# A change to a kernel

A Trainium2 kernel in Tile. Each change is traced through the code before it is run; then its result is given, and at the end why.

## The inputs

From the reference program:

~~~python
D_MODEL = 1024
BATCH = 1
SEQ = 256
DEPTH = 2
GRID_W = 64
CTX_LEN = 256
NA_HEADS = 8
HEAD_DIM = 64
NA_WIDTH = NA_HEADS * HEAD_DIM
WIN_H_MAX = 8
WIN_W = 16
QBLK_W = 16
KBLK_W = QBLK_W + WIN_W
ROPE_THETA = 100.0
HY_WIDTH = 512
HY_ORDER = 2
HY_SHORT = 3
HY_BANDS = 16
HY_EMB = 1 + 2 * HY_BANDS
HY_FILTER_HIDDEN = 64
HY_SIN_FREQ = 1.0
HY_MAX_DECAY = math.log(1e-2) / 0.3
HY_MIN_DECAY = math.log(1e-2) / 1.5
N_BRANCH = 2
IN_COLS = 3 * NA_WIDTH + (HY_ORDER + 1) * HY_WIDTH + N_BRANCH * D_MODEL
N_GROUPS = 4
EXPERTS_PER_GROUP = 8
N_EXPERTS = N_GROUPS * EXPERTS_PER_GROUP
TOP_K = 2
D_EXPERT = 256
EPS = 1e-6
F32 = jnp.float32
kernel_name = 'hybrid_natten_hyena_hmoe_block'
_drawn_inputs = setup_inputs
def setup_inputs(seed: int = 0) -> dict:
    key = jax.random.key(seed)
    ks = list(jax.random.split(key, 40))
    cnt = [0]
    def nrm(shape, scale):
        k = ks[cnt[0]]
        cnt[0] += 1
        return scale * jax.random.normal(k, shape, F32)
    D = D_MODEL
    G, E, F = N_GROUPS, EXPERTS_PER_GROUP, D_EXPERT
    return {
        'x': nrm((BATCH, SEQ, D), 1.0),
        'c': nrm((BATCH, D), 1.0),
        'ctx': nrm((BATCH, CTX_LEN, D), 1.0),
        'c_ctx': nrm((D,), 1.0),
        'ada_w': nrm((DEPTH, D, 6 * D), 0.5 * D ** -0.5),
        'ada_b': nrm((DEPTH, 6 * D), 0.02),
        'norm_mix': 1.0 + nrm((DEPTH, D), 0.05),
        'norm_ffn': 1.0 + nrm((DEPTH, D), 0.05),
        'w_in': nrm((DEPTH, D, IN_COLS), D ** -0.5),
        'q_norm': 1.0 + nrm((DEPTH, HEAD_DIM), 0.05),
        'k_norm': 1.0 + nrm((DEPTH, HEAD_DIM), 0.05),
        'rpb': nrm((DEPTH, NA_HEADS, 2 * WIN_H_MAX - 1, 2 * WIN_W - 1), 0.1),
        'short_w': nrm((DEPTH, HY_SHORT, (HY_ORDER + 1) * HY_WIDTH), 0.5),
        'short_b': nrm((DEPTH, (HY_ORDER + 1) * HY_WIDTH), 0.02),
        'flt_w1': nrm((DEPTH, HY_EMB, HY_FILTER_HIDDEN), HY_EMB ** -0.5),
        'flt_b1': nrm((DEPTH, HY_FILTER_HIDDEN), 0.1),
        'flt_w2': nrm((DEPTH, HY_FILTER_HIDDEN, HY_FILTER_HIDDEN), HY_FILTER_HIDDEN ** -0.5),
        'flt_b2': nrm((DEPTH, HY_FILTER_HIDDEN), 0.1),
        'flt_w3': nrm((DEPTH, HY_FILTER_HIDDEN, 2 * HY_ORDER * HY_WIDTH), HY_FILTER_HIDDEN ** -0.5),
        'hy_skip': nrm((DEPTH, HY_ORDER, HY_WIDTH), 1.0),
        'w_br_a': nrm((DEPTH, NA_WIDTH, D), NA_WIDTH ** -0.5),
        'w_br_b': nrm((DEPTH, HY_WIDTH, D), HY_WIDTH ** -0.5),
        'w_out': nrm((DEPTH, D, D), D ** -0.5),
        'w_group': nrm((DEPTH, D, G), D ** -0.5),
        'b_group': nrm((DEPTH, G), 0.01),
        'w_router': nrm((DEPTH, D, G * E), D ** -0.5),
        'b_router': nrm((DEPTH, G * E), 0.01),
        'moe_w1': nrm((DEPTH, G, E, D, F), D ** -0.5),
        'moe_w3': nrm((DEPTH, G, E, D, F), D ** -0.5),
        'moe_w2': nrm((DEPTH, G, E, F, D), F ** -0.5),
    }
def setup_inputs(seed=0):
    import zlib
    import numpy as np
    out = dict(_drawn_inputs(seed))
    spreads = {}
    factors = {'q_norm': 8.0,
     'k_norm': 8.0,
     'rpb': 23.03,
     'short_b': 6.476,
     'flt_b1': 5.444,
     'flt_b2': 4.581,
     'b_group': 7.448,
     'b_router': 5.667}
    for name, (base, spread) in spreads.items():
        noise = np.random.default_rng([zlib.crc32(name.encode()), seed]).standard_normal(out[name].shape)
        drawn = base * np.exp(spread * noise) if base else spread * noise
        out[name] = jnp.asarray(drawn.astype(out[name].dtype))
    for name, factor in factors.items():
        out[name] = (out[name] * factor).astype(out[name].dtype)
    return out
~~~

## The kernel

This version passes the check below. Parts that the changes do not touch are left out, as marked.

~~~python
import math
from contextlib import ExitStack
import numpy as np
import concourse.bass as bass
import concourse.tile as tile
from concourse import mybir
from concourse.bass import ds
F32 = mybir.dt.float32
F32R = mybir.dt.float32r
BF16 = mybir.dt.bfloat16
I32 = mybir.dt.int32
AF = mybir.ActivationFunctionType
ALU = mybir.AluOpType
AX = mybir.AxisListType
P = 128
D = 1024
KC = 8
NH = 8
NEG = -1.0e30
EPS = 1e-6
CAP = 64
NEXP = 32
MAXROUND = 8
# ... lines 24 to 27 left out
    rows, cols = pos // 64, pos % 64
# ... lines 29 to 38 left out
def _split_host(a):
    a = np.asarray(a, np.float64).astype(np.float32)
    u = a.view(np.uint32).astype(np.uint64)
    hi = ((u + 0x7FF + ((u >> 12) & 1)) & 0xFFFFF000).astype(np.uint32).view(np.float32)
    lo = (a - hi).astype(np.float32)
    return hi, lo
def _constants():
# ... lines 46 to 57 left out
    L = 256
# ... lines 59 to 66 left out
    tt = (t.astype(np.float32) / np.float32(255)).astype(np.float32)
# ... lines 68 to 141 left out
class Prog:
    def __init__(self, ctx, tc, a, out, dbg=None, stop=None):
        self.tc, self.nc, self.a, self.out, self.dbg, self.stop = tc, tc.nc, a, out, dbg or {}, stop
        nc = self.nc
        self.sp = ctx.enter_context(tc.tile_pool(name="slots", bufs=1))
        self.tp = ctx.enter_context(tc.tile_pool(name="tmp", bufs=1))
        self.cp = ctx.enter_context(tc.tile_pool(name="cst", bufs=1))
        self.pp = ctx.enter_context(tc.tile_pool(name="ps", bufs=1, space=bass.MemoryType.PSUM))
        self.dp = ctx.enter_context(tc.tile_pool(name="dr", bufs=1, space=bass.MemoryType.DRAM))
        self.n = 0
        self.pi = {}
        self.banks = dict(A=[0, 1, 2, 3], B=[4, 5], C=[6], D=[7], G=[0, 1], F=[2, 3], Q=[2, 6], W=[3, 4, 5], X=[7, 2])
    def nm(self, s):
        self.n += 1
        return f"{s}_{self.n}"
    def S(self, k, shape, dt=F32, name="s"):
        return self.sp.tile(shape, dt, tag=f"s{k}", name=self.nm(name))
    def T4(self, shape, dt=F32, name="t4"):
        return self.tp.tile(shape, dt, tag="t4", bufs=2, name=self.nm(name))
    def T2(self, shape, dt=F32, name="t2"):
        return self.tp.tile(shape, dt, tag="t2", bufs=4, name=self.nm(name))
    def TH(self, shape, dt=F32, name="th"):
        return self.tp.tile(shape, dt, tag="th", bufs=2, name=self.nm(name))
    def M2(self, shape, dt=F32, name="m2"):
        return self.tp.tile(shape, dt, tag="m2", bufs=2, name=self.nm(name))
    def st(self, shape, tag, bufs=2, dt=F32):
        return self.cp.tile(shape, dt, tag=tag, bufs=bufs, name=self.nm(tag))
    def ps(self, tag, shape=None, dt=F32):
        banks = self.banks[tag]
        k = banks[self.pi.get(tag, 0) % len(banks)]
        self.pi[tag] = self.pi.get(tag, 0) + 1
        return self.pp.tile(shape or [P, 512], dt, tag=f"p{k}", name=self.nm("p" + tag))
    def load(self, k, ap, shape, name="w", dt=F32):
        t = self.S(k, [P, 2048], dt, name)
        self.nc.sync.dma_start(t, ap)
        if len(shape) == 3:
            return t.rearrange("p (a b) -> p a b", a=shape[1])
        if len(shape) == 4:
            return t.rearrange("p (a b c) -> p a b c", a=shape[1], b=shape[2])
        return t
    def tt(self, out, a, b, op, eng=None):
        (eng or self.nc.vector).tensor_tensor(out=out, in0=a, in1=b, op=op)
    def act(self, out, in_, func=AF.Copy, **kw):
        self.nc.scalar.activation(out, in_, func, **kw)
    def split(self, hi, lo, src, eng=None, act_hi=True):
        if act_hi:
            self.act(hi, src)
        else:
            self.nc.vector.tensor_copy(hi, src)
        self.tt(lo, src, hi.bitcast(F32), ALU.subtract, eng)
    def wsplit(self, hi, lo, src):
        with self.tc.high_priority():
            self.split(hi, lo, src)
    def mm3(self, out, l, r, start, stop):
        (lh, ll), (rh, rl) = l, r
        self.nc.tensor.matmul(out, lh, rh, start=start, stop=False)
        self.nc.tensor.matmul(out, lh, rl, start=False, stop=False)
        self.nc.tensor.matmul(out, ll, rh, start=False, stop=stop)
    def rsq(self, out, in_, n, shape):
        nc = self.nc
        t = self.st(shape, "rsq", 2)
        nc.vector.tensor_scalar(out=t, in0=in_, scalar1=1.0 / n, scalar2=EPS, op0=ALU.mult, op1=ALU.add)
        nc.gpsimd.tensor_tensor(out=out, in0=t, in1=self.mh[:, : shape[1]], op=ALU.pow)
    def tap(self, name, ap, idx=None):
        if name in self.dbg:
            d = self.dbg[name]
            self.nc.sync.dma_start(d if idx is None else d[idx], ap)
    def build(self):
        nc, a = self.nc, self.a
        self.filter_hidden()
        cst = self.cp.tile([P, 592], F32, name="cst")
# ... lines 213 to 216 left out
        self.ones = cst[:, 128:256]
# ... lines 218 to 221 left out
        self.sums = [self.dp.tile([2 * n * P, D], F32, name=f"ybuf{n}") for n in (4, 2)]
        self.rows = [self.dp.tile([n * P, D], F32, name=f"h2d{n}") for n in (4, 2)]
        self.mh = self.cp.tile([P, 32], F32, name="mh")
        nc.vector.memset(self.mh, -0.5)
        self.ub = self.cp.tile([P, 256], BF16, name="ub")
        nc.vector.tensor_copy(self.ub[:, 0:P], cst[:, 128:256])
        nc.vector.tensor_copy(self.ub[:, P : 2 * P], up)
        self.idr = self.cp.tile([P, P], F32R, name="idr")
        nc.vector.tensor_copy(self.idr, cst[:, 0:128])
        self.cc = self.cp.tile([P, KC, 32], F32, tag="cc", name="cc")
        nc.sync.dma_start(self.cc, a["cc"].rearrange("p (k m) -> p k m", k=KC))
        self.act(self.cc, self.cc, AF.Silu)
        self.e0 = self.cp.tile([P, 32], F32, name="e0")
        nc.vector.memset(self.e0, 0.0)
        nc.vector.memset(self.e0[:, 0:1], 1.0)
        self.modd = self.dp.tile([2, 4, 2, D], F32, name="modd")
        self.CM = [self.cp.tile([P, 2, 2, KC], F32, name=f"CM{l}") for l in range(2)]
        self.AB = [self.cp.tile([P, 2, 2, KC], F32, name=f"AB{l}") for l in range(2)]
        self.nmix = self.cp.tile([P, 2, KC], F32, name="nmix")
# ... lines 241 to 262 left out
            self.ada_ps = self.ps("D")
# ... lines 264 to 280 left out
        for half in range(2):
# ... lines 282 to 289 left out
            self.ada_ps = self.ps("D")
# ... lines 291 to 294 left out
    def ada_finish(self, l, g):
# ... lines 296 to 299 left out
            pt = self.ps("D", [P, 4, P])
# ... lines 301 to 308 left out
        else:
# ... lines 310 to 314 left out
            pt = self.ps("D", [P, 4, P])
# ... lines 316 to 321 left out
            for j in range(4):
                pidx = 2 * (g - 1) + j // 2
                nc.sync.dma_start(self.modd[l, pidx, :, (j % 2) * 512 : (j % 2) * 512 + 512], md[32 * j : 32 * j + 2, :])
    def early_win(self):
        ws = [self.load((16, 18)[c], self.a["win"][1, 6 + c], [P, KC, 256], "win") for c in range(2)]
        parts = []
        for n in range(2):
            wsp = self.S((12, 11)[n], [P, 2, KC, P], F32R, name="wsp")
            self.split(wsp[:, 0], wsp[:, 1], ws[n // 2][:, :, n % 2 * P : n % 2 * P + P])
            parts.append(wsp)
        return ws, parts
    def bcast(self, l, pidx, k, ns):
        t = self.T4([P, 1, D], name="bc") if k is None else self.S(k, [P, 2, D], name="bc")
        for s in range(ns):
            self.nc.sync.dma_start(t[:, s, :], self.modd[l, pidx, s : s + 1, :].partition_broadcast(P)[:, 0, :])
        return t
    def layer(self, l):
        nc, a = self.nc, self.a
        full = l == 0
        nt = 4 if full else 2
        ns = nt // 2
        nw = nt * P
        prm = self.st([P, 176], "prm", 1)
        nc.sync.dma_start(prm, a["prm"][l])
        wslots = [4, 5, 6]
        early = [] if full else list(self.early[1])
        wi, wsi = [0], [0]
        wss = [7, 8, 9]
        def wslot():
            wi[0] += 1
            return wslots[(wi[0] - 1) % len(wslots)]
        aring, ai = [6, 7, 8, 9, 12, 4, 5], [0]
        def aslot():
            ai[0] += 1
            return aring[(ai[0] - 1) % len(aring)]
        def wsslot():
            wsi[0] += 1
            return wss[(wsi[0] - 1) % len(wss)]
# ... lines 360 to 363 left out
        def hpart(kc, t0, t1):
            if full:
                return hT[kc // 4][:, kc % 4, t0:t1], hT[2 + kc // 4][:, kc % 4, t0:t1]
            s, t0, t1 = t0 // 256, t0 % 256, (t1 - 1) % 256 + 1
            return hT[2 * s][:, kc, t0:t1], hT[2 * s + 1][:, kc, t0:t1]
# ... lines 369 to 405 left out
        def proj_T(w, mt):
            if early:
                wsp = early.pop(0)
            else:
                wsp = self.S(wsslot(), [P, 2, KC, P], F32R, name="wsp")
                (self.wsplit if full or wsi[0] > 6 else self.split)(wsp[:, 0], wsp[:, 1], w[:, :, mt * P : mt * P + P])
            pt = self.ps("A", [P, nw])
            for kc in range(KC):
                self.mm3(pt, (wsp[:, 0, kc, :], wsp[:, 1, kc, :]), hpart(kc, 0, nw), kc == 0, kc == KC - 1)
            return pt
# ... lines 416 to 428 left out
        def by_parity(m, u):
            tr = self.ps("A", [P, nt, P])
            uq = u.rearrange("p (s q r) -> p s r q", s=ns, r=2)
            for i in range(nt):
                nc.tensor.transpose(tr[:, i, :], uq[:, i // 2, i % 2, :], self.ident)
            cs = slice((m % 4) * P, (m % 4) * P + P)
            if m < 4:
                for s in range(ns):
                    self.split(vS[s][:, 0, :, cs], vS[s][:, 1, :, cs], tr[:, 2 * s : 2 * s + 2, :])
            else:
                self.act(x1[:, :, cs], tr)
# ... lines 440 to 506 left out
        def load_H(o):
            t = self.S(14 if full else 16, [P, 2, 2, 512], name="H")
            nc.sync.dma_start(t, self.Hd[l, o].rearrange("p (x j c) -> p x j c", x=2, j=2))
            return t
        def conv_freq(zin, H):
# ... lines 512 to 514 left out
            for j in range(2):
                Z = []
# ... lines 517 to 539 left out
        H = load_H(0)
# ... lines 541 to 553 left out
        H = load_H(1)
# ... lines 555 to 572 left out
        for _ in qkv_steps:
# ... lines 574 to 598 left out
        def to_T(src, dst_ap):
            pt = self.ps("D", [P, 4, P])
            for b in range(4):
                nc.tensor.transpose(pt[:, b, :], src[:, b * P : b * P + P], self.ident)
            self.act(dst_ap, pt)
# ... lines 604 to 645 left out
        if full:
            zero = self.S(9, [P, D], name="zero")
            nc.gpsimd.memset(zero, 0.0)
            for n in range(2):
                for i in range((8, 4)[n]):
                    nc.sync.dma_start(self.sums[n][i * P : i * P + P, :], zero)
        def softmax_T(sc, qt, h, win, PT):
            pr = self.T2([P, 512] if win else [P, 256], name="pr")
            nk = 512 if win else 256
# ... lines 655 to 677 left out
            pt = self.ps("D", [P, 4, P])
# ... lines 679 to 682 left out
        def heads(win):
            for pair in range(4):
                pv = self.ps("C", [P, 256])
                PT = [self.T4([P, 4 if win else 2, 256], name="PT") for _ in range(2)]
# ... lines 687 to 760 left out
        V = nc.vector
# ... lines 762 to 771 left out
        lg = lg.rearrange("p (i n) -> p i n", i=nt)
        bb = bb.rearrange("p (s n) -> p s n", s=ns)
        for s in range(ns):
            self.tt(wrs[:, s], wr, self.CM[l][:, 1, s, :].unsqueeze(2).to_broadcast([P, KC, 36]), ALU.mult)
            pb = self.ps("C", [P, 36])
            for kc in range(KC):
                nc.tensor.matmul(pb, self.ones, wrs[:, s, kc, :], start=kc == 0, stop=kc == KC - 1)
            self.tt(bb[:, s], pb, rt[:, 288:324], ALU.add)
            self.tt(wrs[:, s], wr, self.CM[l][:, 0, s, :].unsqueeze(2).to_broadcast([P, KC, 36]), ALU.mult)
        g1b = self.bcast(l, 0, 16 if full else None, ns)
        if full:
            xm = self.load_x(14, 15)
        else:
            xm = self.xres
        ssq = [self.st([P, 2], "ss", 4) for i in range(nt)]
        for half in range(2):
            hs = slice(half * 512, half * 512 + 512)
            def mms(i, k, wsp):
                for kk in range(2):
                    yh, yl = yy(2 * k + kk)
                    self.mm3(pts[i], (yh[:, i * P : i * P + P], yl[:, i * P : i * P + P]),
                             (wsp[:, 0, kk, :], wsp[:, 1, kk, :]), 2 * k + kk == 0, 2 * k + kk == 7)
            if half:
                wslots[:], wss[:] = [4, 5], [7, 8, 9, 6]
# ... lines 796 to 805 left out
            for i in range(nt):
                for k in range(4 if half else 0):
                    mms(i, k, wsps[k])
                x_ = xm[i // 2][:, i % 2, hs]
                xg = self.T2([P, 512], name="xg")
                self.tt(xg, pts[i], g1b[:, i // 2, hs], ALU.mult)
                self.tt(x_, x_, xg, ALU.add)
                pt = self.ps("B", [P, 4, P])
                for k4 in range(4):
                    nc.tensor.transpose(pt[:, k4, :], x_[:, k4 * P : k4 * P + P], self.ident)
                xt = self.T2([P, 4, P], name="xmT")
                self.act(xt, pt)
# ... lines 818 to 820 left out
                if half:
                    self.tt(lg[:, i, :], lg[:, i, :], pl, ALU.add)
                else:
                    V.tensor_copy(lg[:, i, :], pl)
                self.act(xg, x_, AF.Square, accum_out=ssq[i][:, half : half + 1])
        for i in range(nt):
            self.tap("xm", xm[i // 2][:, i % 2, :], (l, i))
        if self.stop == f"merge{l}":
            return
        self.moe(l, nt, ns, xm, ssq, rtr, lg, bb)
    def load_x(self, *slots):
        xs = []
        for j, k in enumerate(slots):
            t = self.S(k, [P, 2, D], name="x")
            for i in range(2):
                self.nc.sync.dma_start(t[:, i, :], self.a["xt"][2 * j + i])
            xs.append(t)
        return xs
    def load_ft(self, k):
        ft = self.S(k, [P, 2, 2, 4, P], F32R, name="ft")
        self.nc.gpsimd.dma_start(ft, self.a["fmain"].rearrange("p (x r k q) -> p x r k q", x=2, r=2, k=4))
        return ft
    def sin_reduced(self, dst, src):
        nc = self.nc
        t = self.T2([P, 256], name="sr")
        c1, c2 = 6.28125, 2.0 * math.pi - 6.28125
        nc.vector.tensor_scalar(out=t, in0=src, scalar1=1.0 / (2.0 * math.pi), scalar2=12582912.0, op0=ALU.mult, op1=ALU.add)
        nc.vector.tensor_scalar(out=t, in0=t, scalar1=-12582912.0, scalar2=None, op0=ALU.add)
        nc.vector.scalar_tensor_tensor(out=src, in0=t, scalar=-c1, in1=src, op0=ALU.mult, op1=ALU.add)
        nc.vector.scalar_tensor_tensor(out=src, in0=t, scalar=-c2, in1=src, op0=ALU.mult, op1=ALU.add)
        nc.vector.tensor_scalar(out=src, in0=src, scalar1=math.pi, scalar2=-math.pi, op0=ALU.min, op1=ALU.max)
        self.act(dst, src, AF.Sin)
    def filter_hidden(self):
        nc, a = self.nc, self.a
        self.Hd = self.dp.tile([2, 2, P, 2048], F32, name="Hd")
        self.rn = [self.cp.tile([P, 2, 4], F32, name=f"rn{l}") for l in range(2)]
# ... lines 857 to 874 left out
    def filter_load(self, sw3, sdc, sft):
        nc, a = self.nc, self.a
        w3 = self.S(sw3, [P, 2, 1024], name="w3")
        skb = []
        nc.sync.dma_start(w3[:, 0, :], a["flt"][0, :, 258:1282])
        dcy = self.load(sdc, a["dcy"], [P, 2, 2, 512], "dcy")
        ft = self.load_ft(sft)
        nc.sync.dma_start(w3[:, 1, :], a["flt"][1, :, 258:1282])
        self.fin = w3, dcy, ft, skb
        self.skip_load(0)
    def skip_load(self, l):
        skb = self.T4([P, D], name="skb")
        self.nc.sync.dma_start(skb, self.a["skip"][l].partition_broadcast(P)[:, 0, :])
        self.fin[3].append(skb)
    def filter(self, l, o, sdd, kH, pA, pB, pC):
# ... lines 890 to 924 left out
        H = self.S(kH, [P, 2, 2, 512], name="H")
# ... lines 926 to 933 left out
                else:
                    self.act(H[:, 1, j, :], pz)
        nc.sync.dma_start(self.Hd[l, o], H.rearrange("p x j c -> p (x j c)"))
    def moe(self, l, nt, ns, xm, ssq, rtr, lg, bb):
        nc, a = self.nc, self.a
        full = l == 0
        sy0, sy1 = (17, 18) if full else (10, 13)
        if full:
            sc2b = self.bcast(l, 2, sy0, ns)
            sh2b = self.bcast(l, 1, sy1, ns)
        else:
            b2 = self.S(sy0, [P, 2, D], name="bc")
            for s in range(2):
                nc.sync.dma_start(b2[:, s, :], self.modd[l, 2 - s, 0:1, :].partition_broadcast(P)[:, 0, :])
            sc2b, sh2b = b2[:, 0:1, :], b2[:, 1:2, :]
        rss = []
        for i in range(nt):
            self.tt(ssq[i][:, 0:1], ssq[i][:, 0:1], ssq[i][:, 1:2], ALU.add)
            rs = self.st([P, 1], "rs", 4)
            self.rsq(rs, ssq[i][:, 0:1], D, [P, 1])
            rss.append(rs)
            nc.vector.scalar_tensor_tensor(out=lg[:, i, :], in0=lg[:, i, :], scalar=rs, in1=bb[:, i // 2, :],
                                           op0=ALU.mult, op1=ALU.add)
        V = nc.vector
        B3 = [P, nt, 4]
        iot = self.iota
        gl = lg[:, 0:nt, 0:4]
        el = lg[:, 0:nt, 4:36]
        scr = rtr[:, 0:1200] if full else rtr[:, 256:1000]
        off = [0]
        def st3(w, tag):
            o_ = off[0]
            off[0] += nt * w
            return scr[:, o_ : o_ + nt * w].rearrange("p (i w) -> p i w", i=nt)
        def first_max(src, w, tag):
            mx = st3(1, "m" + tag)
            V.tensor_reduce(out=mx, in_=src, axis=AX.X, op=ALU.max)
            oh = st3(w, "o" + tag)
            self.tt(oh, src, mx.to_broadcast([P, nt, w]), ALU.is_equal)
            rv = st3(w, "r" + tag)
            self.tt(rv, oh, self.rev[:, 0:w].unsqueeze(1).to_broadcast([P, nt, w]), ALU.mult)
            m2 = st3(1, "n" + tag)
            V.tensor_reduce(out=m2, in_=rv, axis=AX.X, op=ALU.max)
            self.tt(oh, rv, m2.to_broadcast([P, nt, w]), ALU.is_equal)
            return oh, mx
        rev = scr[:, 1168:1200] if full else scr[:, 712:744]
        V.tensor_scalar(out=rev, in0=iot[:, 0:32], scalar1=-1.0, scalar2=64.0, op0=ALU.mult, op1=ALU.add)
# ... lines 981 to 983 left out
        V.tensor_scalar(out=pen, in0=goh, scalar1=-NEG, scalar2=NEG, op0=ALU.mult, op1=ALU.add)
# ... lines 985 to 988 left out
        V.scalar_tensor_tensor(out=em, in0=o1, scalar=2.0 * NEG, in1=em, op0=ALU.mult, op1=ALU.add)
        o2, m2 = first_max(em, 32, "b")
        sel = st3(32, "sel")
        selb = self.cp.tile([P, 4, 32], BF16, tag="selb", bufs=1, name=self.nm("selb"))
# ... lines 993 to 1005 left out
                nc.tensor.matmul(pq[:, i, :], up_b if j == i else ones_b, selb[:, j, :], start=j == 0, stop=j == i)
        V.scalar_tensor_tensor(out=pos[:, 0:nt, :], in0=pq, scalar=1.0, in1=sel, op0=ALU.add, op1=ALU.mult)
        hd2 = self.rows[l]
        for i in range(nt):
            x_, sc_ = xm[i // 2][:, i % 2, :], sc2b[:, i // 2, :]
            h2 = sc_ if full and i == 1 else self.T4([P, D], name="h2")
            if i < nt - 1:
                V.scalar_tensor_tensor(out=h2, in0=x_, scalar=rss[i], in1=sc_, op0=ALU.mult, op1=ALU.mult)
            else:
                self.act(h2, x_, scale=rss[i])
                self.tt(h2, h2, sc_, ALU.mult, nc.gpsimd)
            self.tt(h2, h2, sh2b[:, i // 2, :], ALU.add, nc.gpsimd)
            nc.scalar.dma_start(hd2[i * P : i * P + P, :], h2)
        V.tensor_scalar(out=wv[:, :, :, 2], in0=o2, scalar1=float(nt * P), scalar2=None, op0=ALU.mult)
        ybuf = self.sums[l]
        BIG = float(1 << 20)
        xgs = (2, 3) if full else (12, 10)
        xts = (1, 17) if full else (1, 0)
        def onehot(q):
            pq = self.T2([P, nt, 4, CAP], BF16, name="pq")
            self.tt(pq, pos[:, 0:nt, 4 * q : 4 * q + 4].unsqueeze(3).to_broadcast([P, nt, 4, CAP]),
                    iot.unsqueeze(1).unsqueeze(1).to_broadcast([P, nt, 4, CAP]), ALU.is_equal)
            return pq.rearrange("p i e s -> p i (e s)")
        def learn(q, pqf, v0, v1):
            ip = self.ps("C", [P, 2, v1 - v0])
            for j in range(2):
                for e in range(2):
                    x = 2 * j + e
                    for i in range(nt):
                        nc.tensor.matmul(ip[64 * e : 64 * e + 64, j, :], pqf[:, i, CAP * x : CAP * x + CAP],
                                         wv[:, i, 4 * q + x, v0:v1], start=i == 0, stop=i == nt - 1)
            return ip
        def index(z, ip):
            w4 = self.st([P, 3, 2], "w4", 4)
            V.tensor_reduce(out=w4[:, 0], in_=ip[:, :, 0:2], axis=AX.X, op=ALU.add)
            V.tensor_reduce(out=w4[:, 1], in_=ip[:, :, 0:3], axis=AX.X, op=ALU.add)
            V.tensor_scalar(out=w4[:, 2], in0=w4[:, 0], scalar1=0.0, scalar2=BIG, op0=ALU.is_equal, op1=ALU.mult)
            gi = self.st([P, 2, 2], "gi", 8, I32)
            V.scalar_tensor_tensor(out=gi, in0=w4[:, 0:2], scalar=-1.0, in1=w4[:, 2].unsqueeze(1).to_broadcast([P, 2, 2]),
                                   op0=ALU.add, op1=ALU.add)
            z.update(w4=w4, gi=gi)
        def weights(z, ip):
            z["cw"] = self.st([P, 2], "cws", 6)
            V.tensor_reduce(out=z["cw"], in_=ip, axis=AX.X, op=ALU.add)
        def pull(q, z):
            z["xg"] = xg = self.S(xgs[q % 2], [P, 2, D], name="xg")
            if q < 2:
                nc.gpsimd.memset(xg, 0.0)
            for j in range(2):
                nc.gpsimd.indirect_dma_start(out=xg[:, j, :], out_offset=None, in_=hd2[:, :],
                                             in_offset=bass.IndirectOffsetOnAxis(ap=z["gi"][:, 0, j : j + 1], axis=0),
                                             bounds_check=nt * P - 1, oob_is_err=False)
        quads, first = [{}, {}], []
        for q in range(2):
            first.append(onehot(q))
# ... lines 1061 to 1066 left out
        V.tensor_reduce(out=gp, in_=ge, axis=AX.X, op=ALU.add)
# ... lines 1068 to 1072 left out
        V.tensor_scalar(out=dn, in0=ex, scalar1=1.0, scalar2=None, op0=ALU.add)
# ... lines 1074 to 1091 left out
        posd = self.dp.tile([P, nt, NEXP], F32, name=self.nm("posd"))
        cwd = self.dp.tile([P, nt, NEXP], F32, name=self.nm("cwd"))
        nc.sync.dma_start(posd, pos[:, 0:nt, :])
        nc.sync.dma_start(cwd, cw)
        pc = self.ps("C", [P, 32])
        for i in range(nt):
            nc.tensor.matmul(pc, ones_b, selb[:, i, :], start=i == 0, stop=i == nt - 1)
        mxc = self.st([P, 1], "mxc", 1)
        V.tensor_reduce(out=mxc, in_=pc, axis=AX.X, op=ALU.max)
        mi = self.cp.tile([P, 1], I32, tag="mi", bufs=1, name=self.nm("mi"))
        V.tensor_scalar(out=mxc, in0=mxc, scalar1=-1.0, scalar2=None, op0=ALU.add)
        V.tensor_copy(mi, mxc)
        V.tensor_scalar(out=mi, in0=mi, scalar1=6, scalar2=None, op0=ALU.arith_shift_right)
        g2 = self.bcast(l, 3, 0, ns) if full else None
        def prepare(q):
            quads.append({})
            ip = learn(q, onehot(q), 0, 6)
            index(quads[q], ip)
            weights(quads[q], ip[:, :, 3:6])
        def turn(q):
            z = quads[q]
            xT = self.S(xts[q % 2], [P, KC, 256], name="xT")
            for j in range(2):
                for kp in range(2):
                    px = self.ps("G", [P, 4, P])
                    for k4 in range(4):
                        kc = 4 * kp + k4
                        nc.tensor.transpose(px[:, k4, :], z["xg"][:, j, kc * P : kc * P + P], self.ident)
                    self.act(xT[:, 4 * kp : 4 * kp + 4, j * P : j * P + P], px)
            z["xT"] = xT
        def spread(q):
            z = quads[q]
            z["PT"] = []
            for j in range(2):
                d = self.st([P, 2 * nt], "dt", 2)
                V.tensor_scalar(out=d, in0=self.cst[:, 576 : 576 + 2 * nt], scalar1=-1.0, scalar2=z["w4"][:, 0, j : j + 1],
                                op0=ALU.mult, op1=ALU.add)
                t = self.T2([P, 4, P], F32R, name="PT")
                self.tt(t.rearrange("p i (b s) -> p (i b) s", b=2)[:, 0 : 2 * nt, :], d.unsqueeze(2).to_broadcast([P, 2 * nt, CAP]),
                        iot.unsqueeze(1).to_broadcast([P, 2 * nt, CAP]), ALU.is_equal)
                z["PT"].append(t)
        def scatter(Y, gi, j):
            nc.gpsimd.indirect_dma_start(out=ybuf[:, :], out_offset=bass.IndirectOffsetOnAxis(ap=gi[:, 1, j : j + 1], axis=0),
                                         in_=Y, in_offset=None, bounds_check=2 * nt * P - 1, oob_is_err=False)
        def collect():
            nonlocal g2
            if not full:
                g2 = self.bcast(l, 3, 20, ns)
            yr = self.S(21, [P, 2, D], name="yr") if full else None
            for i in range(nt):
                yt = [self.T4([P, D], name="yt") for _ in range(2)] if i % 2 or not full else [yr[:, 0, :], yr[:, 1, :]]
                for k in range(2):
                    nc.gpsimd.dma_start(yt[k], ybuf[(k * nt + i) * P : (k * nt + i) * P + P, :])
                ya, x_ = yt[0], xm[i // 2][:, i % 2, :]
                self.tt(ya, ya, yt[1], ALU.add, nc.gpsimd)
                self.tt(ya, ya, g2[:, i // 2, :], ALU.mult)
                self.tt(x_, x_, ya, ALU.add)
        ssn = [self.st([P, 2], "ss", 4) for _ in range(nt if full else 0)]
        rsn = [self.st([P, 1], "rs", 4) for _ in range(nt if full else 0)]
        def residual(i, half, y, q=8):
            hs = slice(half * 512, half * 512 + 512)
            x_, g_ = xm[i // 2][:, i % 2, hs], g2[:, i // 2, hs]
            if not full:
                ya = self.M2([P, 512], name="xg")
                self.tt(ya, y, g_, ALU.mult)
                self.tt(x_, x_, ya, ALU.add)
                return
            if i > 1 and (q == 7 or y is None):
                if not rest:
                    rest.append(self.S(21, [P, 2, D], name="rest"))
                ya = rest[0][:, i % 2, hs]
            else:
                ya = (self.T4 if half else self.M2)([P, 512], name="xg")
            if y is not None:
                self.tt(ya, y, g_, ALU.mult)
            if q != 7 or i < 2:
                self.tt(x_, x_, ya, ALU.add)
            if q > 6 and (i < 2 or y is None):
                self.act(ya, x_, AF.Square, accum_out=ssn[i][:, half : half + 1])
                if half:
                    self.tt(ssn[i][:, 0:1], ssn[i][:, 0:1], ssn[i][:, 1:2], ALU.add)
                    self.rsq(rsn[i], ssn[i][:, 0:1], D, [P, 1])
        rest = []
        rounds = nc.values_load(mi[0:1, 0:1], min_val=0, max_val=nt * P // CAP - 1)
        prepare(2)
        self.first_round(l, nt, quads, (prepare, pull, turn, spread, scatter, collect, residual), (xgs, xts))
        with self.tc.If(rounds > 0), self.tc.For_i(0, rounds * NEXP, 1) as iv:
            self.overflow(l, nt, iv, posd, cwd, hd2, residual, (17, 18, 20) if full else (7, 9, 15))
        if not full:
            for i in range(nt):
                for hs in (slice(0, 512), slice(512, D)):
                    nc.sync.dma_start(self.out[0, i * P : i * P + P, hs], xm[0][:, i, hs])
        self.xres, self.rsn = xm, rsn
        self.residual = residual
    def hidden(self, pa, cws):
        nc = self.nc
        sl = self.TH([P, 256], name="sl")
        self.act(sl, pa[:, 0:256], AF.Silu)
        hd = self.TH([P, 256], name="hd")
        nc.vector.scalar_tensor_tensor(out=hd, in0=sl, scalar=cws, in1=pa[:, 256:512], op0=ALU.mult, op1=ALU.mult)
        ptt = self.ps("X", [P, 2, P])
        for fc in range(2):
            nc.tensor.transpose(ptt[:, fc, :], hd[:, fc * P : fc * P + P], self.ident)
        hdT = self.M2([P, 2, P], name="hdT")
        self.act(hdT, ptt)
        return hdT
    def first_round(self, l, nt, quads, parts, ys):
        nc, a = self.nc, self.a
        prepare, pull, turn, spread, scatter, collect, residual = parts
        full = l == 0
        wt, done, ri = {}, set(), [0]
        if full:
            order = [(e + d, k) for e in range(0, NEXP, 2) for k in range(3) for d in range(2)]
            ring = [10, 11, 12, 13, 19, 20, 4, 5, 6, 7, 8, 9, 16, 18]
        else:
            order = [(e, k) for e in range(NEXP) for k in range(3)]
            order[84:] = [(e, k) for e in range(28, 32) for k in range(2)] + [(e, 2) for e in range(28, 32)]
            ring = [15, 18, 11, 13, 16, 21, 2, 3, 17, 19, 4, 5, 6, 7, 8, 9]
        nr = len(ring)
        def fetch():
            while ri[0] < 96 and (ri[0] < nr or order[ri[0] - nr] in done):
                (e, k), s = order[ri[0]], ring[ri[0] % nr]
                ri[0] += 1
                if full or ri[0] < 95:
                    wt[(e, k)] = self.load(s, a["wexp"][l, e, k], [P, 4, 512] if k < 2 else [P, 2, D], "we")
                    continue
                wt[(e, k)] = self.S(s, [P, 2, D], name="we")
                for half in range(2 if ri[0] == 96 else 0):
                    for x in (e - 1, e):
                        hs = slice(half * 512, half * 512 + 512)
                        nc.sync.dma_start(wt[(x, k)][:, :, hs], a["wexp"][l, x, k].rearrange("p (f n) -> p f n", f=2)[:, :, hs])
        def w13(p, xT, fill):
            pa = self.ps("W")
            j = p % 2
            for kc in range(KC):
                for e in range(2):
                    cs = slice((2 * j + e) * CAP, (2 * j + e) * CAP + CAP)
                    nc.tensor.matmul(pa[64 * e : 64 * e + 64, :], xT[:, kc, cs], wt[(2 * p + e, kc // 4)][:, kc % 4, :],
                                     start=kc == 0, stop=kc == KC - 1)
                if kc % 4 == 3:
                    done.update([(2 * p, kc // 4), (2 * p + 1, kc // 4)])
                    fetch()
                if fill:
                    fill.pop(0)()
            return pa
        def w2(p, hdT, out):
            def unit(half):
                py = self.ps("W")
                hs = slice(half * 512, half * 512 + 512)
                for fc in range(2):
                    for e in range(2):
                        nc.tensor.matmul(py[64 * e : 64 * e + 64, :], hdT[:, fc, 64 * e : 64 * e + 64],
                                         wt[(2 * p + e, 2)][:, fc, hs], start=fc == 0, stop=fc == 1)
                out(half, hs, py)
                if half:
                    done.update([(2 * p, 2), (2 * p + 1, 2)])
                    fetch()
            return [lambda: unit(0), lambda: unit(1)]
        def to_rows(gi, j):
            Y = self.T4([P, D], name="Y")
            def out(half, hs, py):
                self.act(Y[:, hs], py)
                if half:
                    scatter(Y, gi, j)
            return out
        def to_parts(Y):
            return lambda half, hs, py: self.split(Y[:, 0, hs], Y[:, 1, hs], py)
        def combine(q):
            Ys, PT = quads[q]["Y"], quads[q]["PT"]
            order = [(i, half) for i in range(nt) for half in range(2)]
            if not full:
                order = [(i, half) for half in range(2) for i in range(nt)]
            def unit(m, i, half):
                pc = self.ps("G" if q == 6 or m % 4 > 1 else "Q")
                hs = slice(half * 512, half * 512 + 512)
                n = 0
                for j in range(2):
                    for x in range(2):
                        nc.tensor.matmul(pc, PT[j][:, i, :], Ys[j][:, x, hs], start=n == 0, stop=n == 3)
                        n += 1
                residual(i, half, pc, q)
            return [lambda x=x: unit(*x) for x in [(n, *o) for n, o in enumerate(order)]]
        fetch()
        turn(0)
        fill = []
        for q in range(8):
            z = quads[q]
            z["Y"], outs = [], []
            for j in range(2):
                if q < 6:
                    outs.append(to_rows(z["gi"], j))
            if q < 6:
                pull(q + 2, quads[q + 2])
            if q < 5:
                prepare(q + 3)
            elif q > 5:
                spread(q)
            hdT = self.hidden(w13(2 * q, z["xT"], fill), z["cw"][:, 0:1])
            if q > 5:
                z["Y"].append(self.S(ys[0][q % 2], [P, 2, D], F32R, name="Y"))
                outs.append(to_parts(z["Y"][0]))
            fill = w2(2 * q, hdT, outs[0])
            if q == 6:
                collect()
            if q == 7:
                last = combine(6)
                fill += last[:6]
            hdT = self.hidden(w13(2 * q + 1, z["xT"], fill), z["cw"][:, 1:2])
            if q > 5:
                z["Y"].append(self.S(ys[1][q % 2], [P, 2, D], F32R, name="Y"))
                outs.append(to_parts(z["Y"][1]))
            fill = w2(2 * q + 1, hdT, outs[1])
            if q < 7:
                turn(q + 1)
            elif full:
                self.early = self.early_win()
        for u in fill + last[6:] + combine(7):
            u()
    def overflow(self, l, nt, iv, posd, cwd, hd2, add, slots):
        nc, a, V = self.nc, self.a, self.nc.vector
        e = iv % NEXP
        r = iv // NEXP + 1
        sc3 = self.S(slots[0], [P, 128], name="ov")
        pe, va, io = sc3[:, 0:4], sc3[:, 8:16].rearrange("p (i v) -> p i v", v=2), sc3[:, 64 : 64 + CAP]
        nc.sync.dma_start(pe[:, 0:nt].unsqueeze(2), posd[:, :, ds(e, 1)])
        nc.sync.dma_start(va[:, 0:nt, 1:2], cwd[:, :, ds(e, 1)])
        nc.sync.dma_start(io, a["iotr"][ds(r, 1), :, :].rearrange("e p i -> p (e i)"))
# ... lines 1319 to 1321 left out
        PT = self.S(slots[1], [CAP, 4, P], F32R, name="oPT")
        pp_ = self.ps("D", [CAP, 4, P], F32R)
# ... lines 1324 to 1333 left out
        V.tensor_scalar(out=cs[:, 2:3], in0=cs[:, 0:1], scalar1=0.0, scalar2=float(1 << 20), op0=ALU.is_equal, op1=ALU.mult)
        V.scalar_tensor_tensor(out=cs[:, 2:3], in0=cs[:, 0:1], scalar=-1.0, in1=cs[:, 2:3], op0=ALU.add, op1=ALU.add)
# ... lines 1336 to 1356 left out
        V.scalar_tensor_tensor(out=hd, in0=sl, scalar=cs[:, 1:2], in1=pa[:, 256:512], op0=ALU.mult, op1=ALU.mult)
        ptt = self.ps("D", [P, 2, CAP])
# ... lines 1359 to 1362 left out
        for half in range(2):
# ... lines 1364 to 1377 left out
def body(tc, aps, out, dbg=None, stop=None):
    with ExitStack() as ctx:
        Prog(ctx, tc, aps, out, dbg, stop).build()
def kernel(**inputs):
# ... lines 1382 to 1386 left out
    for name, arr in arrays.items():
        feed[f"in_{name}_dram"] = arr
        aps[name] = nc.dram_tensor(f"in_{name}_dram", arr.shape, mybir.dt.from_np(arr.dtype), kind="ExternalInput").ap()
    out = nc.dram_tensor("out_0_dram", (1, 256, D), F32, kind="ExternalOutput").ap()
# ... lines 1391 to 1395 left out
~~~

## The check

Each version is built for the chip and then run in the instruction-level simulator with its race detector on. The run must end, and the outputs must be finite and agree with the reference within bounds. A version can fail by a data race, a semaphore race, a deadlock, NaN or inf, wrong values, a read of memory that it has not written, or a refusal by the build. The simulator fills memory that was never written with NaN and refuses most reads of bytes that still belong to an earlier tile. Tile gives a tile its slot at its first write; tiles of one tag take their slots in the order in which the code first writes them, while other ready work may be reordered; a deadlock over slots is found when the kernel is built. The race detector takes semaphore waits and drains, with what follows from them, as order. Queue order serves between TensorE's matmuls and transposes, except in the row-tile case below; on another engine it does not order a compute instruction's write after an earlier compute instruction's read, whatever the distance. It also counts as data races, when nothing orders them, two engines on one PSUM bank and 32-partition quadrant, reads included; two matmuls from different row tiles of one tiling mode into one bank and quadrant; and two Pool instructions in which different Q7 cores both read or both write the same 16 partitions, the cores being counted from each operand's start partition. A wait on an engine's compute instruction covers its earlier compute instructions. Most reads of SBUF or PSUM bytes last written under another tensor's name are refused, padding included.

## Change 1, to the kernel above

~~~diff
--- before.py
+++ after.py
@@ -326,7 +326,7 @@
         ws = [self.load((16, 18)[c], self.a["win"][1, 6 + c], [P, KC, 256], "win") for c in range(2)]
         parts = []
         for n in range(2):
-            wsp = self.S((12, 11)[n], [P, 2, KC, P], F32R, name="wsp")
+            wsp = self.S((8, 9)[n], [P, 2, KC, P], F32R, name="wsp")
             self.split(wsp[:, 0], wsp[:, 1], ws[n // 2][:, :, n % 2 * P : n % 2 * P + P])
             parts.append(wsp)
         return ws, parts
@@ -343,7 +343,7 @@
         nw = nt * P
         prm = self.st([P, 176], "prm", 1)
         nc.sync.dma_start(prm, a["prm"][l])
-        wslots = [4, 5, 6]
+        wslots = [4, 5, 6] if full else [6, 4, 5]
         early = [] if full else list(self.early[1])
         wi, wsi = [0], [0]
         wss = [7, 8, 9]
@@ -783,7 +783,17 @@
             xm = self.load_x(14, 15)
         else:
             xm = self.xres
+        if full:
+            sc2b = self.bcast(l, 2, 17, ns)
+            sh2b = self.bcast(l, 1, 18, ns)
+        else:
+            b2 = self.S(10, [P, 2, D], name="bc")
+            for s in range(2):
+                nc.sync.dma_start(b2[:, s, :], self.modd[l, 2 - s, 0:1, :].partition_broadcast(P)[:, 0, :])
+            sc2b, sh2b = b2[:, 0:1, :], b2[:, 1:2, :]
+        h2 = [sc2b[:, i // 2, :] if i % 2 else self.T4([P, D], name="h2") for i in range(nt)]
         ssq = [self.st([P, 2], "ss", 4) for i in range(nt)]
+        rss = [self.st([P, 1], "rs", 4) for i in range(nt)]
         for half in range(2):
             hs = slice(half * 512, half * 512 + 512)
             def mms(i, k, wsp):
@@ -810,6 +820,7 @@
                 xg = self.T2([P, 512], name="xg")
                 self.tt(xg, pts[i], g1b[:, i // 2, hs], ALU.mult)
                 self.tt(x_, x_, xg, ALU.add)
+                self.tt(h2[i][:, hs], x_, sc2b[:, i // 2, hs], ALU.mult)
                 pt = self.ps("B", [P, 4, P])
                 for k4 in range(4):
                     nc.tensor.transpose(pt[:, k4, :], x_[:, k4 * P : k4 * P + P], self.ident)
@@ -823,11 +834,19 @@
                 else:
                     V.tensor_copy(lg[:, i, :], pl)
                 self.act(xg, x_, AF.Square, accum_out=ssq[i][:, half : half + 1])
+                if half:
+                    self.tt(ssq[i][:, 0:1], ssq[i][:, 0:1], ssq[i][:, 1:2], ALU.add)
+                    self.rsq(rss[i], ssq[i][:, 0:1], D, [P, 1])
+                    V.scalar_tensor_tensor(out=h2[i], in0=h2[i], scalar=rss[i], in1=sh2b[:, i // 2, :],
+                                           op0=ALU.mult, op1=ALU.add)
+                    nc.scalar.dma_start(self.rows[l][i * P : i * P + P, :], h2[i])
+                    V.scalar_tensor_tensor(out=lg[:, i, :], in0=lg[:, i, :], scalar=rss[i], in1=bb[:, i // 2, :],
+                                           op0=ALU.mult, op1=ALU.add)
         for i in range(nt):
             self.tap("xm", xm[i // 2][:, i % 2, :], (l, i))
         if self.stop == f"merge{l}":
             return
-        self.moe(l, nt, ns, xm, ssq, rtr, lg, bb)
+        self.moe(l, nt, ns, xm, rtr, lg)
     def load_x(self, *slots):
         xs = []
         for j, k in enumerate(slots):
@@ -934,26 +953,9 @@
                 else:
                     self.act(H[:, 1, j, :], pz)
         nc.sync.dma_start(self.Hd[l, o], H.rearrange("p x j c -> p (x j c)"))
-    def moe(self, l, nt, ns, xm, ssq, rtr, lg, bb):
+    def moe(self, l, nt, ns, xm, rtr, lg):
         nc, a = self.nc, self.a
         full = l == 0
-        sy0, sy1 = (17, 18) if full else (10, 13)
-        if full:
-            sc2b = self.bcast(l, 2, sy0, ns)
-            sh2b = self.bcast(l, 1, sy1, ns)
-        else:
-            b2 = self.S(sy0, [P, 2, D], name="bc")
-            for s in range(2):
-                nc.sync.dma_start(b2[:, s, :], self.modd[l, 2 - s, 0:1, :].partition_broadcast(P)[:, 0, :])
-            sc2b, sh2b = b2[:, 0:1, :], b2[:, 1:2, :]
-        rss = []
-        for i in range(nt):
-            self.tt(ssq[i][:, 0:1], ssq[i][:, 0:1], ssq[i][:, 1:2], ALU.add)
-            rs = self.st([P, 1], "rs", 4)
-            self.rsq(rs, ssq[i][:, 0:1], D, [P, 1])
-            rss.append(rs)
-            nc.vector.scalar_tensor_tensor(out=lg[:, i, :], in0=lg[:, i, :], scalar=rs, in1=bb[:, i // 2, :],
-                                           op0=ALU.mult, op1=ALU.add)
         V = nc.vector
         B3 = [P, nt, 4]
         iot = self.iota
@@ -1006,16 +1008,6 @@
                 nc.tensor.matmul(pq[:, i, :], up_b if j == i else ones_b, selb[:, j, :], start=j == 0, stop=j == i)
         V.scalar_tensor_tensor(out=pos[:, 0:nt, :], in0=pq, scalar=1.0, in1=sel, op0=ALU.add, op1=ALU.mult)
         hd2 = self.rows[l]
-        for i in range(nt):
-            x_, sc_ = xm[i // 2][:, i % 2, :], sc2b[:, i // 2, :]
-            h2 = sc_ if full and i == 1 else self.T4([P, D], name="h2")
-            if i < nt - 1:
-                V.scalar_tensor_tensor(out=h2, in0=x_, scalar=rss[i], in1=sc_, op0=ALU.mult, op1=ALU.mult)
-            else:
-                self.act(h2, x_, scale=rss[i])
-                self.tt(h2, h2, sc_, ALU.mult, nc.gpsimd)
-            self.tt(h2, h2, sh2b[:, i // 2, :], ALU.add, nc.gpsimd)
-            nc.scalar.dma_start(hd2[i * P : i * P + P, :], h2)
         V.tensor_scalar(out=wv[:, :, :, 2], in0=o2, scalar1=float(nt * P), scalar2=None, op0=ALU.mult)
         ybuf = self.sums[l]
         BIG = float(1 << 20)
@@ -1050,7 +1042,7 @@
         def pull(q, z):
             z["xg"] = xg = self.S(xgs[q % 2], [P, 2, D], name="xg")
             if q < 2:
-                nc.gpsimd.memset(xg, 0.0)
+                self.act(xg, self.ones[:, 0:1].unsqueeze(2).to_broadcast([P, 2, D]), scale=0.0)
             for j in range(2):
                 nc.gpsimd.indirect_dma_start(out=xg[:, j, :], out_offset=None, in_=hd2[:, :],
                                              in_offset=bass.IndirectOffsetOnAxis(ap=z["gi"][:, 0, j : j + 1], axis=0),
@@ -1102,7 +1094,7 @@
         V.tensor_scalar(out=mxc, in0=mxc, scalar1=-1.0, scalar2=None, op0=ALU.add)
         V.tensor_copy(mi, mxc)
         V.tensor_scalar(out=mi, in0=mi, scalar1=6, scalar2=None, op0=ALU.arith_shift_right)
-        g2 = self.bcast(l, 3, 0, ns) if full else None
+        g2 = None
         def prepare(q):
             quads.append({})
             ip = learn(q, onehot(q), 0, 6)
@@ -1133,19 +1125,23 @@
         def scatter(Y, gi, j):
             nc.gpsimd.indirect_dma_start(out=ybuf[:, :], out_offset=bass.IndirectOffsetOnAxis(ap=gi[:, 1, j : j + 1], axis=0),
                                          in_=Y, in_offset=None, bounds_check=2 * nt * P - 1, oob_is_err=False)
-        def collect():
+        def collect(i):
             nonlocal g2
-            if not full:
-                g2 = self.bcast(l, 3, 20, ns)
-            yr = self.S(21, [P, 2, D], name="yr") if full else None
-            for i in range(nt):
-                yt = [self.T4([P, D], name="yt") for _ in range(2)] if i % 2 or not full else [yr[:, 0, :], yr[:, 1, :]]
-                for k in range(2):
-                    nc.gpsimd.dma_start(yt[k], ybuf[(k * nt + i) * P : (k * nt + i) * P + P, :])
-                ya, x_ = yt[0], xm[i // 2][:, i % 2, :]
-                self.tt(ya, ya, yt[1], ALU.add, nc.gpsimd)
-                self.tt(ya, ya, g2[:, i // 2, :], ALU.mult)
-                self.tt(x_, x_, ya, ALU.add)
+            if i == 0:
+                g2 = self.bcast(l, 3, 0 if full else 20, ns)
+            if full and i % 2 == 0:
+                yr = self.S(21, [P, 2, D], name="yr")
+                yt = [yr[:, 0, :], yr[:, 1, :]]
+            else:
+                yt = [self.T4([P, D], name="yt") for _ in range(2)]
+            for k in range(2):
+                nc.gpsimd.dma_start(yt[k], ybuf[(k * nt + i) * P : (k * nt + i) * P + P, :])
+            def add():
+                x_ = xm[i // 2][:, i % 2, :]
+                self.tt(yt[0], yt[0], yt[1], ALU.add)
+                self.tt(yt[0], yt[0], g2[:, i // 2, :], ALU.mult)
+                self.tt(x_, x_, yt[0], ALU.add)
+            return add
         ssn = [self.st([P, 2], "ss", 4) for _ in range(nt if full else 0)]
         rsn = [self.st([P, 1], "rs", 4) for _ in range(nt if full else 0)]
         def residual(i, half, y, q=8):
@@ -1203,14 +1199,15 @@
         if full:
             order = [(e + d, k) for e in range(0, NEXP, 2) for k in range(3) for d in range(2)]
             ring = [10, 11, 12, 13, 19, 20, 4, 5, 6, 7, 8, 9, 16, 18]
+            seq = (ring + [0]) * 4 + ring * 3
         else:
             order = [(e, k) for e in range(NEXP) for k in range(3)]
             order[84:] = [(e, k) for e in range(28, 32) for k in range(2)] + [(e, 2) for e in range(28, 32)]
-            ring = [15, 18, 11, 13, 16, 21, 2, 3, 17, 19, 4, 5, 6, 7, 8, 9]
-        nr = len(ring)
+            seq = [15, 18, 11, 13, 16, 21, 2, 3, 17, 19, 4, 5, 6, 7, 8, 9] * 6
+        prev = [max([-1] + [m for m in range(n) if seq[m] == seq[n]]) for n in range(96)]
         def fetch():
-            while ri[0] < 96 and (ri[0] < nr or order[ri[0] - nr] in done):
-                (e, k), s = order[ri[0]], ring[ri[0] % nr]
+            while ri[0] < 96 and (prev[ri[0]] < 0 or order[prev[ri[0]]] in done):
+                (e, k), s = order[ri[0]], seq[ri[0]]
                 ri[0] += 1
                 if full or ri[0] < 95:
                     wt[(e, k)] = self.load(s, a["wexp"][l, e, k], [P, 4, 512] if k < 2 else [P, 2, D], "we")
@@ -1256,24 +1253,22 @@
             return out
         def to_parts(Y):
             return lambda half, hs, py: self.split(Y[:, 0, hs], Y[:, 1, hs], py)
-        def combine(q):
-            Ys, PT = quads[q]["Y"], quads[q]["PT"]
-            order = [(i, half) for i in range(nt) for half in range(2)]
-            if not full:
-                order = [(i, half) for half in range(2) for i in range(nt)]
-            def unit(m, i, half):
-                pc = self.ps("G" if q == 6 or m % 4 > 1 else "Q")
-                hs = slice(half * 512, half * 512 + 512)
-                n = 0
-                for j in range(2):
-                    for x in range(2):
-                        nc.tensor.matmul(pc, PT[j][:, i, :], Ys[j][:, x, hs], start=n == 0, stop=n == 3)
-                        n += 1
-                residual(i, half, pc, q)
-            return [lambda x=x: unit(*x) for x in [(n, *o) for n, o in enumerate(order)]]
+        units = [(i, half) for i in range(2) for half in range(2)]
+        if not full:
+            units = [(i, half) for half in range(2) for i in range(2)]
+        held = {}
+        def add(q, i, half):
+            hs = slice(half * 512, half * 512 + 512)
+            for j in range(2):
+                for x in range(2):
+                    nc.tensor.matmul(held[i, half], quads[q]["PT"][j][:, i, :], quads[q]["Y"][j][:, x, hs],
+                                     start=q == 6 and j + x == 0, stop=q == 7 and j + x == 2)
+        def open_(i, half):
+            held[i, half] = self.ps("G" if len(held) < 2 else "Q")
+            add(6, i, half)
         fetch()
         turn(0)
-        fill = []
+        fill, adds = [], []
         for q in range(8):
             z = quads[q]
             z["Y"], outs = [], []
@@ -1287,16 +1282,23 @@
             elif q > 5:
                 spread(q)
             hdT = self.hidden(w13(2 * q, z["xT"], fill), z["cw"][:, 0:1])
+            if q == 7:
+                for u in adds:
+                    u()
+                adds = [collect(i) for i in range(nt // 2, nt)]
+                self.banks["X"] = [7]
             if q > 5:
                 z["Y"].append(self.S(ys[0][q % 2], [P, 2, D], F32R, name="Y"))
                 outs.append(to_parts(z["Y"][0]))
             fill = w2(2 * q, hdT, outs[0])
             if q == 6:
-                collect()
+                adds = [collect(i) for i in range(nt // 2)]
             if q == 7:
-                last = combine(6)
-                fill += last[:6]
+                fill += [lambda x=x: open_(*x) for x in units]
             hdT = self.hidden(w13(2 * q + 1, z["xT"], fill), z["cw"][:, 1:2])
+            if q == 7:
+                for u in adds:
+                    u()
             if q > 5:
                 z["Y"].append(self.S(ys[1][q % 2], [P, 2, D], F32R, name="Y"))
                 outs.append(to_parts(z["Y"][1]))
@@ -1305,8 +1307,18 @@
                 turn(q + 1)
             elif full:
                 self.early = self.early_win()
-        for u in fill + last[6:] + combine(7):
+        for u in fill:
             u()
+        for i, half in units:
+            add(7, i, half)
+            residual(i, half, held[i, half], 7)
+        for i in range(2, nt):
+            for half in range(2):
+                held[i, half] = self.ps("G" if i == 2 else "Q")
+                for q in (6, 7):
+                    add(q, i, half)
+                residual(i, half, held[i, half], 7)
+        self.banks["X"] = [7, 2]
     def overflow(self, l, nt, iv, posd, cwd, hd2, add, slots):
         nc, a, V = self.nc, self.a, self.nc.vector
         e = iv % NEXP
~~~

### Trace

**Step 1. Inventory.**
- `early_win`: split parts move from tags s12, s11 to s8, s9.
- `layer`: `wslots` for layer 1 becomes 6, 4, 5.
- Merge: `sc2b`/`sh2b` (s17/s18, or s10 in layer 1), `h2` and `rss` are created earlier. The product, norm, shift, row store and `lg` scaling move into the loop.
- `moe`: the blocks that did this work are removed.
- `pull`: a ScalarE copy with scale 0 replaces the Pool memset.
- `g2`: its load moves into `collect(0)`. `collect(i)` now returns its adds.
- `fetch`: `seq` and `prev` replace the modulo ring, and s0 joins four turns in layer 0.
- `combine` becomes `add`/`open_`, with groups held in banks 0, 1, 2, 6. X is restricted to bank 7 for a while.

**Step 2. Expert ring, layer 0.** `seq = (ring + [0]) * 4 + ring * 3` has 60 + 42 = 102 entries, and 96 are used. Trip 0 has s10. Trip 14 has s0 with `prev` -1, so the first `fetch` issues 15 loads. Trip 15 has s10 with `prev` 0. Trip 60 has s10 with `prev` 45, and trip 73 has s18 with `prev` 58. The last trips 94 and 95 are (30,2) and (31,2), with offsets 34 % 14 = 6 and 7, hence s4 and s5. Could a weight be used before its fetch? Distances are 14 or 15, a pair consumes 6, and `done` advances in that order. No missing key appears. Layer 1's `* 6` gives 96 entries with period 16, the old sequence.

**Step 3. Who holds s8, s9, s16, s18 at `early_win`?** It is traced before the final `w2(15)`, so a slot holding (30,2) or (31,2) would be dangerous. Trips 84 to 87 have offsets 24 to 27, so indices 10 to 13: s8, s9, s16, s18, holding (28,0), (29,0), (28,1), (29,1). All are read in `w13(14)`, which comes earlier. The final `w2` weights are in s4 and s5, which layer 1 takes after s6; s6 was last used by trip 82. In layer 1 `wsslot` begins at 7, and `early.pop(0)` consumes the s8/s9 parts before 8 and 9 come round. No cycle in the printed lines.

**Step 4. s0 and `g2`.** The last s0 weight is trip 59, (19,2), whose `w2(9)` runs as fill in `w13(10)`, q=5. `collect(0)` writes `g2` in s0 at q=6. The first reader of `g2` is an add at q=7. Order is sound. Layer 1 uses s20, outside its ring.

**Step 5. Modulation in the merge.** `h2` in layer 0 is T4, `sc2b[:, 0]`, T4, `sc2b[:, 1]`. Does the in-place row destroy a scale still needed? In half 0, i=0 reads columns 0:512 of row 0, then i=1 overwrites them. In half 1, i=0 reads columns 512:1024, still intact, then i=1 overwrites them and finishes its whole row. Rows 2 and 3 repeat this in `sc2b[:, 1]`. Layer 1 has i=0 in T4 and i=1 in `b2[:, 0]`, with the shift in `b2[:, 1]`. Both halves are written before the full-width `scalar_tensor_tensor`, which computes x·sc·rs + sh as before.

**Step 6. Statistics and logits.** At half 1 the Square has just written `ssq[i][:, 1:2]`; the add and `rsq` follow, tracked by Tile. `lg[:, i]` has received both halves before scaling. Tag "rs" has four buffers, for four `rss`; `rsn` is first written much later. Pool's pow is on SBUF, legal.

**Step 7. T4 pressure in the merge.** Two buffers: layer 0 holds h2[0] and h2[2] with `g1b` in s16; layer 1 holds `g1b` and h2[0]. Both total two. The printed loop otherwise takes T2. Lines 796 to 805 and 818 to 820 are left out.

**Step 8. Earlier life of s17, s18, s10.** If `yy` tiles lived there into half 1, the product of half 0 would wait on later matmuls. Lines 687 to 760 are left out, so the occupant cannot be named; no printed line puts one there. This remains a risk, not a finding.

**Step 9. `modd` availability.** `ada_finish` writes parameters 0 and 1 for g=1, and 2 and 3 for g=2. The new read of parameter 2 comes earlier. The router lines just above already use `self.CM[l][:, 0, s, :]`, the factor multiplying the router's weights, which suggests that group 2 is finished. `ada_finish` is partly left out.

**Step 10. The zero fill.** `self.ones[:, 0:1].unsqueeze(2)` is [P,1,1], broadcast to [P,2,1024]; Copy of 1.0 × 0.0 is finite zero. The Trainium skill's ScalarE page gives func(scale·in + bias), an fp32 SBUF input and output being ordinary. Both xg slots are fully written before the gathers.

**Step 11. `collect`.** Layer 0 at q=6: the last scatter, `w2(11)`, ran as fill inside `w13(12)`, before the reads. collect(0) uses s21; collect(1) uses both T4 buffers. From there to the adds, the printed code takes no T4 tile. At q=7 the adds are traced before collect(2) and collect(3) take s21 and T4 again. Their adds follow `w13(15)`, before `residual` takes T4 or `rest` takes s21. Layer 1 alternates collect(0) and collect(1) the same way.

**Step 12. Held PSUM groups.** `len(held)` is 0, 1, 2, 3 before assignment, giving G, G, Q, Q: banks 0, 1, 2, 6. Could another group clear their bits? After opening, `w13`/`w2` use banks 3, 4, 5. X's sixteenth call would have chosen bank 2, but `self.banks["X"] = [7]` is set before it. C's last call was `prepare(7)` at q=4, and G's last turn was at q=6. The PSUM page of the Trainium skill says that `first_mm` clears only its own bank and quadrants, so the sums survive.

**Step 13. Flags and operands.** `start` is true only for q=6, j=x=0; `stop` only for q=7, j=x=1. Eight matmuls make each sum. quads[6]["Y"][1] is finished by the fill of `w13(14)`, before `open_` runs in the fill of `w13(15)`: six entries against eight pops. quads[7]["Y"] is complete after `for u in fill`. Four PT tiles fill the four T2 buffers, with no other T2 request before the end.

**Step 14. Residual.** Layer 0, i<2: added once with q=7, then squared. For i of 2 and 3, y·g goes to `rest`; `q != 7` keeps it from x until the later call with `y is None`. The held value now includes q=6, so nothing is lost or doubled. Banks 0, 1, 2, 6 are retaken after their readers. Layer 1's four units cover all rows.

**Step 15. Forecast.** No printed line leads to a fault. The riskiest new access is the long accumulation in bank 2, closed by `self.banks["X"] = [7]`. The residual doubt is a slot cycle from the earlier s17/s18/s10 loads. The version is expected to pass.

Verdict before the run: it passes the check (chance of passing: 77 in 100).

### Result

The version deadlocked.

~~~text
DeadlockException: Deadlock detected!
Tile we_1806_9748 (needed by I-9749, InstDMACopy from kernel.py::176) is waiting for a slot of tag 's15' of pool 'slots' (bufs=1); all of that tag's slots are held by x_815_4407.
Tile wsp_1328_6804 (needed by I-6805, InstActivation from kernel.py::185) is waiting for a slot of tag 's8' of pool 'slots' (bufs=1); all of that tag's slots are held by wsp_1233_6351.
Tile wsp_1333_6843 (needed by I-6844, InstActivation from kernel.py::185) is waiting for a slot of tag 's9' of pool 'slots' (bufs=1); all of that tag's slots are held by wsp_1234_6354.
Tile wsp_1337_6880 (needed by I-6881, InstActivation from kernel.py::185) is waiting for a slot of tag 's7' of pool 'slots' (bufs=1); all of that tag's slots are held by wsp_1324_6767.
Tile oPT_1251_6482 (needed by I-6452, BassTileConditionalBlock from kernel.py::1174) is waiting for a slot of tag 's18' of pool 'slots' (bufs=1); all of that tag's slots are held by win_1232_6349.
Tile win_1368_7126 (needed by I-7127, InstDMACopy from kernel.py::176) is waiting for a slot of tag 's6' of pool 'slots' (bufs=1); all of that tag's slots are held by win_1332_6841.
Tile win_1394_7262 (needed by I-7263, InstDMACopy from kernel.py::176) is waiting for a slot of tag 's4' of pool 'slots' (bufs=1); all of that tag's slots are held by win_1353_6984.
Tile H_1406_7397 (needed by I-7398, InstDMACopy from kernel.py::509) is waiting for a slot of tag 's16' of pool 'slots' (bufs=1); all of that tag's slots are held by H_1378_7197.
Tile win_1422_7462 (needed by I-7463, InstDMACopy from kernel.py::176) is waiting for a slot of tag 's5' of pool 'slots' (bufs=1); all of that tag's slots are held by win_1362_7058.
If the tiles on a line above must be live at the same time, raise bufs= for their tag or give some of them another tag.
  line 1403, in kernel: with tile.TileContext(nc) as tc:
~~~

## Trying a fix

The message shows `oPT_1251`, needed by the conditional block, waiting for s18, held by `win_1232`, the second early window. Both early parts come from window 0, so layer 1 must still split window 1 twice, into s7 and then s8, before s18 is free. The second split, `wsp_1328`, waits for s8, held by `wsp_1233`. That part is released only by layer 1's matmuls, whose input follows the residual that layer 0's `overflow` updates. The block waits for s18 and closes the circle. `(8, 9)` in `early_win` set it off; the waits for s9, s7, s6, s4 and s5 appear downstream. A repair must hold the parts outside `wss`. Restoring s12 and s11 does this with slots that the passing version used.

~~~diff
--- before.py
+++ after.py
@@ -327,5 +327,5 @@
         parts = []
         for n in range(2):
-            wsp = self.S((8, 9)[n], [P, 2, KC, P], F32R, name="wsp")
+            wsp = self.S((12, 11)[n], [P, 2, KC, P], F32R, name="wsp")
             self.split(wsp[:, 0], wsp[:, 1], ws[n // 2][:, :, n % 2 * P : n % 2 * P + P])
             parts.append(wsp)
~~~

Window 1 can now split into s7 and s8 without waiting for x, so s18 is freed for the block. The new ring leaves trip 89, (29,2), in s11 and trip 90, (30,0), in s12. Their readers, `w2(14)` and `w13(15)`, are both traced before `early_win`. No space is added. The rotated `wslots`, the earlier modulation tiles and left-out slot users could still hide a second fault, but a pass is more likely. Chance of passing: 82 in 100.

The patched version passed the check.

The run confirms that s12 and s11 cure the deadlock; the patched version was not run on a chip. It gives up the part of the change that put the early parts in slots last read by `w13(14)`: they now wait for `w2(14)` and `w13(15)`. "A repair must hold the parts outside `wss`" is too strong: giving `oPT` in `overflow` a free tag other than s18 would also break the cycle. The account of the circle rests in part on left-out lines: the calls of `proj_T` that split the second window, the lines that make `hT` from the residual, and the end of `overflow`. The message agrees with it: `wsp_1324` in s7 and `wsp_1328` in s8 are numbered before `win_1332`, the next window.

## Why change 1 failed

The deciding rule is the check's: a tag with one buffer passes to its next tile only after the last use of the present one, and a cycle of such waits is found at the build. Before the change the same tag was shared across the conditional block, but the early parts lay outside `wss`. Both remaining splits could therefore run first and free the window.

On a chip. The build stops while the instructions are being ordered, so no program exists and nothing reaches a chip.

The trace in hindsight. Step 3 went wrong: "`early.pop(0)` consumes the s8/s9 parts before 8 and 9 come round. No cycle in the printed lines." It assumed that consumption in code order is enough, and never asked what the consuming matmuls wait for. It looked only at expert weights as earlier holders of s8, s9, s16 and s18, and never at the overflow block as a later claimant of s18, although the printed call follows `first_round`.

Step 15 put the slot doubt on the earlier s17/s18/s10 loads of the modulation rows, the wrong place for this cycle. Its "No printed line leads to a fault" falls with step 3: the tags of the parts, the order of `wss` and the slots given to `overflow` are all printed. The ring arithmetic of steps 2 and 3 recounts correctly, and the patched version relies on the same ring.

To carry over. When prefetched tiles for the next layer move to other tags, follow each one to the reader that frees it, across any conditional block in between. Check whether a tag that block needs is held by a prefetched tile whose release needs a moved tile's slot.
